# A change to a kernel

A Trainium2 kernel in raw Bass. Each change is traced through the code before it is run; then its result is given, and at the end why.

## The inputs

From the reference program:

~~~python
D_MODEL = 1024
BATCH = 1
SEQ = 512
DEPTH = 2
DEC_BATCH = 8
DEC_SEQ = 16
PAST_LEN = 1024
CHUNK = 64
N_HEADS = 16
HEAD_DIM = D_MODEL // N_HEADS
SB_BLOCK = 128
POOL_WINDOWS = (2, 4, 8, 16)
N_POOL_GROUPS = len(POOL_WINDOWS)
POOL_GROUP = D_MODEL // N_POOL_GROUPS
POOL_MAX = max(POOL_WINDOWS)
D_FF = ((8 * D_MODEL // 3 + 255) // 256) * 256
PLE_DIM = 256
N_POOL = (DEPTH + 1) // 2
N_SB = DEPTH // 2
ALPHA = (2.0 * DEPTH) ** 0.25
BETA = (8.0 * DEPTH) ** -0.25
LN_EPS = 1e-5
SB_SCALE = 1.0 / math.sqrt(HEAD_DIM)
kernel_name = "streaming_pool_stickbreak_hybrid"
_drawn_inputs = setup_inputs
def setup_inputs(seed: int = 0) -> dict:
    key = jax.random.key(seed)
    ks = jax.random.split(key, 20)
    nrm = jax.random.normal
    f32 = jnp.float32
    return {
        "x_prompt": nrm(ks[0], (BATCH, SEQ, D_MODEL), f32),
        "x_sample": nrm(ks[1], (DEC_BATCH, DEC_SEQ, D_MODEL), f32),
        "cache_k": nrm(ks[2], (N_SB, DEC_BATCH, PAST_LEN, N_HEADS, HEAD_DIM), f32),
        "cache_v": nrm(ks[3], (N_SB, DEC_BATCH, PAST_LEN, N_HEADS, HEAD_DIM), f32),
        "state_pool": nrm(ks[4], (N_POOL, DEC_BATCH, POOL_MAX - 1, D_MODEL), f32),
        "p_prompt": nrm(ks[5], (DEPTH, BATCH, SEQ, PLE_DIM), f32),
        "p_sample": nrm(ks[6], (DEPTH, DEC_BATCH, DEC_SEQ, PLE_DIM), f32),
        "ln_g": 1.0 + 0.02 * nrm(ks[7], (DEPTH, 4, D_MODEL), f32),
        "ln_b": 0.02 * nrm(ks[8], (DEPTH, 4, D_MODEL), f32),
        "ffn_w1": nrm(ks[9], (DEPTH, 2, D_MODEL, D_FF), f32) * D_MODEL ** -0.5,
        "ffn_w3": nrm(ks[10], (DEPTH, 2, D_MODEL, D_FF), f32) * D_MODEL ** -0.5,
        "ffn_w2": nrm(ks[11], (DEPTH, 2, D_FF, D_MODEL), f32) * (D_FF ** -0.5 * BETA),
        "pool_w": nrm(ks[12], (N_POOL, N_POOL_GROUPS, POOL_GROUP, POOL_GROUP), f32) * (POOL_GROUP ** -0.5 * BETA),
        "pool_scale": 1.0 + 0.02 * nrm(ks[13], (N_POOL, D_MODEL), f32),
        "sb_w_in": nrm(ks[14], (N_SB, D_MODEL, 3 * D_MODEL), f32) * D_MODEL ** -0.5,
        "sb_w_out": nrm(ks[15], (N_SB, D_MODEL, D_MODEL), f32) * (D_MODEL ** -0.5 * BETA),
        "ple_w_gate": nrm(ks[16], (DEPTH, D_MODEL, D_MODEL), f32) * D_MODEL ** -0.5,
        "ple_b_gate": 0.02 * nrm(ks[17], (DEPTH, D_MODEL), f32),
        "ple_w_proj": nrm(ks[18], (DEPTH, PLE_DIM, D_MODEL), f32) * (PLE_DIM ** -0.5 * BETA),
    }
def setup_inputs(seed=0):
    import zlib
    import numpy as np
    out = dict(_drawn_inputs(seed))
    spreads = {}
    factors = {'pool_scale': 23.673, 'ple_b_gate': 27.28}
    for name, (base, spread) in spreads.items():
        noise = np.random.default_rng([zlib.crc32(name.encode()), seed]).standard_normal(out[name].shape)
        drawn = base * np.exp(spread * noise) if base else spread * noise
        out[name] = __import__('jax').numpy.asarray(drawn.astype(out[name].dtype))
    for name, factor in factors.items():
        out[name] = (out[name] * factor).astype(out[name].dtype)
    return out
~~~

## The kernel

This version passes the check below. Parts that the changes do not touch are left out, as marked.

~~~python
from contextlib import ExitStack
import concourse.bass as bass
from concourse import mybir
P = 128
D_MODEL = 1024
SEQ = 512
DEPTH = 2
DEC_BATCH = 8
DEC_SEQ = 16
PAST = 1024
HEADS = 16
HEAD_DIM = D_MODEL // HEADS
WINDOWS = (2, 4, 8, 16)
PREV = max(WINDOWS) - 1
# ... lines 15 to 20 left out
TOKENS = SEQ + DEC_BATCH * DEC_SEQ
TILES = TOKENS // P
PROMPT_TILES = SEQ // P
HALF = TOKENS // 2
# ... lines 25 to 27 left out
PAIRS = HEADS // 2
SLOT = 12
EXT = PREV + SEQ + DEC_BATCH * (PREV + DEC_SEQ)
SEG = PREV + DEC_SEQ
KEY_BLOCKS = PAST // P
F32 = mybir.dt.float32
F32R = mybir.dt.float32r
I32 = mybir.dt.int32
# ... lines 36 to 49 stand in the diff
        self.n, self.half, self.pairs, self.then = n, half, pairs, then
        self.base = {}
        self.landed = 0
        self.after = None
def plan_stages():
    stages = []
    def add(kind, chunks=(0, 0), **more):
# ... lines 57 to 62 left out
    for layer in range(DEPTH):
        pool = layer % 2 == 0
        last = layer == DEPTH - 1
# ... lines 66 to 85 left out
        after = [s for s in stages[stages.index(st) + 1:] if s.chunks[0]]
        st.after = after[0].chunks if after else None
# ... lines 88 to 118 left out
def streaming_trunk(nc, x_prompt, x_sample, cache_k, cache_v, state_pool, p_prompt, p_sample, ln_g, ln_b, ffn_w1,
# ... lines 120 to 125 left out
    with ExitStack() as ctx:
        def sb(name, shape, dt=F32):
            return ctx.enter_context(nc.sbuf_tensor(name, shape, dt))
        def sem(name):
            return ctx.enter_context(nc.semaphore(name))
# ... lines 131 to 135 left out
        act = sb("act", [P, TOKENS])
        ident = sb("ident", [P, P])
        ident_r = sb("ident_r", [P, P], F32R)
        neg_tri = sb("neg_tri", [P, P])
        neg_ones = sb("neg_ones", [P, P])
        mask_f = sb("mask_f", [P, 2, P])
# ... lines 142 to 148 stand in the diff
        rstd = sb("rstd", [P, TILES])
        gate_b = sb("gate_b", [P, DEPTH, DC])
        scale_p = sb("scale_p", [P, DC])
        at_xt = ctx.enter_context(nc.sbuf_tensor("region_xt", [P, 2 * DC * TOKENS], F32))
        at_gb = ctx.enter_context(nc.sbuf_tensor("region_gb", [P, 2 * D_MODEL], F32))
        arena_bytes = 76288
        at_arena = ctx.enter_context(nc.sbuf_tensor("region_arena", [P, arena_bytes // 4], F32))
        sizes = {at_xt.name: 8 * DC * TOKENS, at_gb.name: 8 * D_MODEL, at_arena.name: arena_bytes}
        used = {}
        def place(where, name, shape, dt=F32, at=None):
            nbytes = 4
            for n in shape[1:]:
                nbytes *= n
            start = used.get(where.name, 0) if at is None else at
            used[where.name] = start + nbytes
            assert used[where.name] <= sizes[where.name], (name, used[where.name], sizes[where.name])
            base = nc.lookup_mls(where.name).memorylocations[0].addr
            return nc.alloc_sbuf_tensor_at(name, shape, dt, offset=base + start)
# ... lines 167 to 172 left out
        b_b = place(at_gb, "b_b", [P, D_MODEL])
        q_t = place(at_gb, "q_t", [P, TOKENS], at=0)
        k_t = place(at_gb, "k_t", [P, TOKENS])
        k_tok = place(at_gb, "k_tok", [P, TILES, P])
        h_hi = place(at_arena, "h_hi", [P, FH, TOKENS], F32R)
        h_lo = place(at_arena, "h_lo", [P, FH, TOKENS], F32R)
# ... lines 179 to 194 stand in the diff
        const_step = sem("const_step")
        const_r = sem("const_r")
        x_loaded = sem("x_loaded")
# ... lines 198 to 231 left out
        k_loaded = [sem("k_loaded0"), sem("k_loaded1")]
        v_loaded = [sem("v_loaded0"), sem("v_loaded1")]
        aux_full = [sem("aux_full_a"), sem("aux_full_v")]
        aux_free = [sem("aux_free_a"), sem("aux_free_v")]
        q_blk_zero = sem("q_blk_zero")
        q_blk_done = sem("q_blk_done")
        z_full = sem("z_full")
# ... lines 239 to 245 stand in the diff
        ot_act = sem("ot_act")
        ot_dve = sem("ot_dve")
        kv_stored = sem("kv_stored")
# ... lines 249 to 252 left out
        def block_source(st, s, i):
# ... lines 254 to 269 left out
            col = bass.ds(i * P, P)
# ... lines 271 to 285 left out
        kc = cache_k[0].rearrange("b (k p) h d -> p b k (h d)", p=P)
        vc = cache_v[0].rearrange("b (k p) h d -> p b k (h d)", p=P)
        def attend_pool(pool, st):
            after(pool, evac_dve, st.base["evac_dve"])
            pool.memset(q_blk[:], 0.0).then_inc(q_blk_zero, 1)
            k_out = new_k_prompt[0, 0].rearrange("(t p) h d -> p t (h d)", p=P)
            v_out = new_v_prompt[0, 0].rearrange("(t p) h d -> p t (h d)", p=P)
            ks_out = new_k_sample[0].rearrange("b s h d -> (b s) (h d)")
# ... lines 294 to 318 stand in the diff
            b = st.base
            def mm(out, w, xx, start=False):
# ... lines 321 to 328 stand in the diff
                aux_wait(i, 1)
                for n, (s, chunks) in enumerate(parts):
                    for half in range(2):
                        ins = products(s, chunks, moving(xt_hi), moving(xt_lo), (6, 7), first=(n == 0),
                                       last=(n == len(parts) - 1), only=(half,))
                        if n == len(parts) - 1:
                            ins.then_inc(aux_full[half], 1)
            def project_q(i):
# ... lines 337 to 339 left out
            def project_v(i):
                pe.wait_ge(w_split, b["w"] + 2 * i + 2)
                project(i, [(0, [(8 + c, c) for c in range(4)]), (1, [(c, 4 + c) for c in range(4)])])
            def project_k(i):
# ... lines 344 to 350 stand in the diff
                ins.then_inc(aux_full[0], 1)
                aux_wait(i, 1)
                pe.transpose(ps[:, 7, 0:P], src[:, SEQ:], ident[:]).then_inc(aux_full[1], 1)
# ... lines 354 to 367 stand in the diff
                    z = ps[:, u % 4, :]
                    if UNITS[u][0] == "p":
                        _, h, part = UNITS[u]
                        rows = slice(HEAD_DIM * h, HEAD_DIM * (h + 1))
                        blocks = {0: [(3, 0, 0), (2, P, 0), (4, 3 * P, 1)], 1: [(1, 0, 0)], 2: [(0, 0, 0)]}[part]
                        first = True
                        for kb, at, mask in blocks:
                            stop = TOKENS if kb == 4 else SEQ
                            n = stop - kb * P
                            mm(z[:, at:at + n], k_t[rows, kb * P:(kb + 1) * P], q_t[rows, kb * P:stop], start=first)
                            ins = mm(z[:, at:at + P], ident_r[:], mask_r[:, mask, :])
                            first = False
                    else:
# ... lines 381 to 399 stand in the diff
                        ins = mm(z[:, 0:n], neg_tri[:], sp[:, at:at + n])
                        kb3, kb2, kb1 = sp[:, 0:P], sp[:, P:3 * P], sp[:, 512:896]
                        later = {0: [(2 * P, 3 * P, kb3)], 1: [(P, 3 * P, kb2), (2 * P, 3 * P, kb3)],
                                 2: [(P, 4 * P, kb1), (2 * P, 4 * P, kb2), (3 * P, 4 * P, kb3)]}[part]
                        for lo, hi, src in later:
# ... lines 405 to 419 stand in the diff
                    if UNITS[u][0] == "p":
                        _, h, part = UNITS[u]
                        rows = slice(HEAD_DIM * h, HEAD_DIM * (h + 1))
                        v = lambda kb: v_tok[:, kb, rows]
                        if part == 0:
                            mm(ps[rows, 4, 3 * P:4 * P], v(3), w[:, 0:P], start=True)
                            mm(ps[rows, 4, 2 * P:4 * P], v(2), w[:, P:3 * P])
                            ins = mm(ps[rows, 5, 0:P], v(4), w[:, 3 * P:4 * P], start=True)
                        elif part == 1:
                            ins = mm(ps[rows, 4, P:4 * P], v(1), w[:, 0:3 * P])
                        else:
                            ins = mm(ps[rows, 4, :], v(0), w)
# ... lines 432 to 453 stand in the diff
                        values(u - 4)
                    if u in fill and not last:
                        fill[u](i + 1)
# ... lines 457 to 462 stand in the diff
            to_tokens(0, v_t, 2)
            to_tokens(0, k_t, 3)
            pair_of_heads(0, False, False)
            with pe.Fori(1, PAIRS - 1) as i:
                pair_of_heads(i, True, False)
            pair_of_heads(PAIRS - 1, True, True)
        block = ctx.enter_context(nc.Block())
        @block.sync
        def _(sp):
            for t in range(PROMPT_TILES):
                sp.dma_start(x[:, t, :], xp[:, t, :]).then_inc(x_loaded, 16)
            sp.dma_start(x[:, PROMPT_TILES, :], xs).then_inc(x_loaded, 16)
            def load_blocks(st, i, wait=True):
                for s in range(2):
                    if wait:
                        sp.wait_ge(w_split, st.base["w"] + 2 * i + s - 1)
                    for c0, n, src in block_source(st, s, i):
                        sp.dma_start(w_raw[:, s, c0:c0 + n, :], src).then_inc(w_loaded[s], 16)
# ... lines 481 to 498 stand in the diff
                if st.kind != "attention":
                    if st.base["w"] == 0:
                        load_blocks(st, 0, wait=False)
                    with sp.Fori(1 if st.base["w"] == 0 else 0, iterations(st)) as i:
# ... lines 503 to 516 left out
        def _(pool):
# ... lines 518 to 526 left out
            def load_gb(st):
                for dst, src in ((g_b, ln_g), (b_b, ln_b)):
                    row = src[st.layer, st.n:st.n + 1, :]
                    pool.dma_start(dst[:, :], row.broadcast_to([P, D_MODEL])).then_inc(gb_loaded, 16)
# ... lines 531 to 536 left out
            load_p(0)
            pool.memset(ident[:], 0.0)
# ... lines 539 to 545 stand in the diff
            link(pool.affine_select(out=ident[:], in_=ident[:], compare_op=ALU.not_equal, fill=1.0, base=0,
                                    pattern=[[-1, P]], channel_multiplier=1))
            link(pool.affine_select(out=neg_tri[:], in_=neg_tri[:], compare_op=ALU.is_ge, fill=0.0, base=0,
                                    pattern=[[-1, P]], channel_multiplier=1))
            link(pool.affine_select(out=mask_f[:], in_=mask_f[:], compare_op=ALU.is_gt, fill=MASKED, base=0,
                                    pattern=[[0, 2], [1, P]], channel_multiplier=-1))
            own = mask_f[:, 1, :].rearrange("p (b s) -> p b s", s=DEC_SEQ)
# ... lines 553 to 555 left out
            for st in stages:
# ... lines 557 to 576 left out
                    pool.dma_start(state_t[:, :], state_pool[0].rearrange("b r d -> (b r) d")).then_inc(state_loaded, 16)
                    pool.memset(ext[:, :, 0:PREV], 0.0).then_inc(ext_zero, 1)
# ... lines 579 to 585 stand in the diff
            pool.wait_ge(pool_stored, 16 * (1 + DEC_BATCH))
            pool.wait_ge(kv_stored, 64 * PAIRS)
            pool.wait_ge(y_stored, 32)
        @block.scalar
        def _(se):
            def cvt(st, n, s, landed_at):
                k = st.chunks[s]
                se.wait_ge(w_loaded[s], landed_at)
                se.activation(w_hi[:, s, 0:k, :], w_raw[:, s, 0:k, :], ACT.Copy).then_inc(w_hi_done, 1)
# ... lines 595 to 601 left out
            first = next(s for s in stages if s.chunks[0])
            for st in stages:
                b = st.base
                if st.kind == "norm":
                    for t in range(TILES + 1):
# ... lines 607 to 609 left out
                        if t >= 1 and st.then != "none":
# ... lines 611 to 614 left out
                            if st.then == "split":
                                se.activation(xt_hi[:, :, n * P:(n + 1) * P],
                                              tile.rearrange("p (c t) -> p c t", t=P), ACT.Copy).then_inc(x_hi_done, 1)
                            elif n < PROMPT_TILES:
                                se.activation(ext[:, :, PREV + n * P:PREV + (n + 1) * P],
                                              tile.rearrange("p (c t) -> p c t", t=P), ACT.Copy).then_inc(x_hi_done, 1)
                            else:
                                for q in range(2):
                                    cc = slice(4 * q, 4 * q + 4)
                                    own = ext[:, cc, PREV + SEQ:].rearrange("p c (b s) -> p c b s", s=SEG)
# ... lines 625 to 631 left out
                elif st.kind == "window":
                    se.wait_ge(state_full, 1)
                    for q in range(2):
                        own = ext[:, 4 * q:4 * q + 4, PREV + SEQ:].rearrange("p c (b s) -> p c b s", s=SEG)
# ... lines 636 to 638 left out
                    for c in range(DC):
                        se.wait_ge(d_done, b["d_done"] + c + 1)
                        se.activation(h_hi[:, c, 0:SEQ], ext[:, c, PREV:PREV + SEQ], ACT.Copy)
                        own = ext[:, c, PREV + SEQ:].rearrange("p (b s) -> p b s", s=SEG)
                        se.activation(h_hi[:, c, SEQ:].rearrange("p (b s) -> p b s", s=DEC_SEQ), own[:, :, PREV:],
                                      ACT.Copy).then_inc(d_hi_done, 1)
                elif st.kind == "ple":
                    for c in range(PLE // P):
                        se.wait_ge(pt_full, b["pt_full"] + c + 1)
                        se.activation(p_hi[:, c, :], ps[:, 4 + 2 * c:6 + 2 * c, :].rearrange("p b n -> p (b n)")[:, 0:TOKENS],
                                      ACT.Copy).then_inc(pt_hi_done, 1)
                elif st.kind == "pair":
                    def pair(i, last):
# ... lines 652 to 657 left out
                        dst = act[:, :].rearrange("p (t n) -> p t n", t=2)
                        if st.what == "ffn":
                            se.activation(dst, gate, ACT.Silu).then_inc(act_done, 1)
# ... lines 661 to 664 left out
                        if st.what == "ffn":
                            se.wait_ge(prod_done, b["prod_done"] + i + 1)
                            se.activation(h_hi[:, bass.ds(i, 1), :], act[:, :].rearrange("p (a n) -> p a n", a=1),
                                          ACT.Copy).then_inc(h_hi_done, 1)
# ... lines 669 to 684 left out
                elif st.kind == "tile":
                    def tiles(i, last):
                        for s in range(2):
                            se.wait_ge(acc_full, b["acc_full"] + 2 * i + s + 1)
                            if st.half == 0:
                                src = ps[:, 4 + 2 * s:6 + 2 * s, 0:HALF]
                                dst = y_t[:, bass.ds(2 * i + s, 1), :].rearrange("p a (t n) -> p (a t) n", t=2)
                                if st.what == "pool":
                                    se.activation(dst, src, ACT.Copy, scale=scale_p[:, bass.ds(2 * i + s, 1)]).then_inc(evac_act, 1)
                                else:
                                    se.activation(dst, src, ACT.Copy, scale=0.5 if st.what == "down" else 1.0).then_inc(evac_act, 1)
                            next_cvt(st, i, s, last)
                    if st.what == "pool":
                        se.wait_ge(small_loaded, 32)
                    with se.Fori(0, DC // 2 - 1) as i:
                        tiles(i, False)
# ... lines 701 to 707 stand in the diff
                        se.activation(dst, src, ACT.Copy, scale=scale).then_inc(aux_free[0], 1)
                    def weights(i, u):
                        se.wait_ge(s_full, NU * i + u + 1)
# ... lines 711 to 717 stand in the diff
                                n = cols_of(u)
                                e = e_buf[:, u % 2, 0:n]
                                se.wait_ge(na_done, NU * i + u + 1)
                                se.activation(e, e, ACT.Exp).then_inc(el_done, 1)
                                se.wait_ge(el_done, 2 * (NU * i + u) + 1)
# ... lines 723 to 730 stand in the diff
                                next_cvt(st, i, u // 2 - 1, last)
                            if u == NU - 1 and not last:
                                aux(i + 1, 0, q_t[:, 0:HALF], SCALE, HALF)
                            if u == NU and not last:
                                aux(i + 1, 1, v_t[:, 0:HALF], 1.0, HALF)
# ... lines 736 to 741 stand in the diff
                        if not last:
                            aux(i + 1, 3, v_tok[:, 0:4, :], tiled=True)
                            aux(i + 1, 4, k_tok[:, 0:4, :], tiled=True)
                    se.preload_act_table_set("natural_log_exp_and_others")
                    aux(0, 0, q_t[:, 0:HALF], SCALE, HALF)
                    aux(0, 1, v_t[:, 0:HALF], 1.0, HALF)
                    aux(0, 2, k_t[:, 0:HALF], 1.0, HALF)
                    aux(0, 3, v_tok[:, 0:4, :], tiled=True)
# ... lines 750 to 753 left out
                    se.wait_ge(ot_dve, PAIRS)
                    for c in range(DC):
                        se.activation(xt_hi[:, c, :], o_t[:, c, :], ACT.Copy).then_inc(x_hi_done, 1)
# ... lines 757 to 759 left out
        def _(ve):
# ... lines 761 to 765 left out
            def cvt(n, s, k):
                ve.wait_ge(w_hi_done, n + 1)
                ve.tensor_tensor(w_lo[:, s, 0:k, :], w_raw[:, s, 0:k, :], w_hi[:, s, 0:k, :].bitcast(F32),
                                 ALU.subtract).then_inc(w_split, 1)
# ... lines 770 to 774 left out
            first = next(s for s in stages if s.chunks[0])
# ... lines 776 to 778 left out
            for st in stages:
                b = st.base
                if st.kind == "norm":
# ... lines 782 to 792 left out
                    def normalise(t):
# ... lines 794 to 799 left out
                        ve.scalar_tensor_tensor(x[:, t, :], x[:, t, :], rstd[:, t:t + 1], b_b[:, :],
                                                ALU.mult, ALU.add).then_inc(x_norm, 1)
                    def low(t):
# ... lines 803 to 805 left out
                        ve.tensor_tensor(xt_lo[:, :, cols],
                                         ps[:, bank:bank + 2, :].rearrange("p b (c t) -> p (b c) t", t=P),
                                         xt_hi[:, :, cols].bitcast(F32), ALU.subtract).then_inc(x_lo_done, 1)
                    if st.what == "norm" and stages[stages.index(st) - 1].kind == "tile" and st.n == 1 and st.layer == 0:
                        ve.wait_ge(pool_stored, 16 * (1 + DEC_BATCH))
# ... lines 811 to 820 left out
                elif st.kind == "window":
# ... lines 822 to 824 left out
                    def window(c):
# ... lines 826 to 837 left out
                        ve.scalar_tensor_tensor(ext[:, c, PREV:], src[:, PREV:EXT], 1.0 / w, ext[:, c, PREV:],
                                                ALU.mult, ALU.subtract).then_inc(d_done, 1)
                    def low(c):
# ... lines 841 to 843 left out
                        own = ext[:, c, PREV + SEQ:].rearrange("p (b s) -> p b s", s=SEG)
                        ve.tensor_tensor(h_lo[:, c, SEQ:].rearrange("p (b s) -> p b s", s=DEC_SEQ), own[:, :, PREV:],
                                         h_hi[:, c, SEQ:].bitcast(F32).rearrange("p (b s) -> p b s", s=DEC_SEQ),
                                         ALU.subtract).then_inc(d_lo_done, 1)
# ... lines 848 to 852 left out
                elif st.kind == "ple":
                    for c in range(PLE // P):
                        ve.wait_ge(pt_hi_done, b["pt_hi"] + c + 1)
                        ve.tensor_tensor(p_lo[:, c, :], ps[:, 4 + 2 * c:6 + 2 * c, :].rearrange("p b n -> p (b n)")[:, 0:TOKENS],
                                         p_hi[:, c, :].bitcast(F32), ALU.subtract).then_inc(pt_lo_done, 1)
                elif st.kind == "pair":
                    def pair(i, last):
# ... lines 860 to 864 left out
                        if st.what == "ffn":
                            ve.tensor_tensor(gate, gate, up, ALU.mult).then_inc(prod_done, 1)
                            ve.wait_ge(h_hi_done, b["h_hi"] + i + 1)
                            ve.tensor_tensor(h_lo[:, bass.ds(i, 1), :], act[:, :].rearrange("p (a n) -> p a n", a=1),
                                             h_hi[:, bass.ds(i, 1), :].bitcast(F32), ALU.subtract).then_inc(h_lo_done, 1)
# ... lines 870 to 876 left out
                elif st.kind == "tile":
                    def tiles(i, last):
                        for s in range(2):
                            if st.half == 1:
                                ve.wait_ge(acc_full, b["acc_full"] + 2 * i + s + 1)
                                dst = y_t[:, bass.ds(2 * i + s, 1), :].rearrange("p a (t n) -> p (a t) n", t=2)
                                ve.scalar_tensor_tensor(dst, ps[:, 4 + 2 * s:6 + 2 * s, 0:HALF], 0.5, dst,
                                                        ALU.mult, ALU.add).then_inc(evac_dve, 1)
                            next_cvt(st, i, s, last)
                    if st.half == 1:
                        after(ve, evac_act, b["evac_act"])
                    with ve.Fori(0, DC // 2 - 1) as i:
                        tiles(i, False)
# ... lines 890 to 896 stand in the diff
                        if scale:
                            ve.tensor_scalar(dst, src, scale, None, ALU.mult).then_inc(aux_free[1], 1)
                        else:
# ... lines 900 to 906 stand in the diff
                                           q_t[rows, SEQ:].rearrange("p (b s) -> p b s", s=DEC_SEQ)).then_inc(q_blk_done, 1)
                    def evac_tokens(i):
                        aux(i, 3, v_tok[:, 4, :], None, P)
                        aux(i, 4, k_tok[:, 4, :], None, P)
                    def pair_of_heads(i, last):
                        def neg_abs(u):
                            n = cols_of(u)
                            ve.wait_ge(z_full, NU * i + u + 1)
                            if u >= 2:
# ... lines 916 to 943 stand in the diff
                            evac_q(i + 1)
# ... lines 945 to 950 stand in the diff
                            past = ps[rows, 5, P:P + 2 * P].rearrange("p (b h s) -> p b h s", h=2, s=DEC_SEQ)[:, :, h, :]
                            ins = ve.tensor_tensor(dst, dst, past, ALU.add)
                        ins.then_inc(ot_dve, 1)
                        ve.wait_ge(kv_stored, 64 * i + 64)
                        if not last:
# ... lines 956 to 964 left out
                    for c in range(DC):
                        ve.wait_ge(x_hi_done, b["x_hi"] + c + 1)
                        ve.tensor_tensor(xt_lo[:, c, :], o_t[:, c, :], xt_hi[:, c, :].bitcast(F32),
                                         ALU.subtract).then_inc(x_lo_done, 1)
# ... lines 969 to 971 left out
        def _(pe):
# ... lines 973 to 986 left out
            for st in stages:
# ... lines 988 to 1034 left out
                elif st.kind == "pair":
# ... lines 1036 to 1038 left out
                    def pair(i, begun):
# ... lines 1040 to 1046 left out
                        own = (xt_hi, xt_lo) if st.what == "ffn" else (p_hi, p_lo)
                        products(1, same(st.chunks[1]), moving(own[0]), moving(own[1]), (2, 3)).then_inc(up_full, 1)
# ... lines 1049 to 1105 left out
~~~

## The check

Each version is built for the chip and then run in the instruction-level simulator with its race detector on. The run must end, and the outputs must be finite and agree with the reference within bounds. A version can fail by a data race, a semaphore race, a deadlock, NaN or inf, wrong values, a read of memory that it has not written, or a refusal by the build. The simulator fills memory that was never written with NaN and refuses most reads of bytes that still belong to an earlier tile. The race detector takes semaphore waits and drains, with what follows from them, as order. Queue order serves between TensorE's matmuls and transposes, except in the row-tile case below; on another engine it does not order a compute instruction's write after an earlier compute instruction's read, whatever the distance. It also counts as data races, when nothing orders them, two engines on one PSUM bank and 32-partition quadrant, reads included; two matmuls from different row tiles of one tiling mode into one bank and quadrant; and two Pool instructions in which different Q7 cores both read or both write the same 16 partitions, the cores being counted from each operand's start partition. A wait on an engine's compute instruction covers its earlier compute instructions. Most reads of SBUF or PSUM bytes last written under another tensor's name are refused, padding included.

## Change 1, to the kernel above

~~~diff
--- before.py
+++ after.py
@@ -36,14 +36,17 @@
 SIGN = -(1 << 31)
 ALU = mybir.AluOpType
 ACT = mybir.ActivationFunctionType
-UNITS = [("p", 0, 0), ("p", 1, 0), ("s", 0), ("p", 0, 1), ("s", 1), ("p", 1, 1), ("s", 2), ("p", 0, 2), ("s", 3),
-         ("p", 1, 2)]
+UNITS = [("p", 0, 0), ("p", 1, 0), ("p", 0, 1), ("s", 0), ("p", 1, 1), ("s", 1), ("p", 0, 2), ("s", 2), ("p", 1, 2),
+         ("s", 3)]
 NU = len(UNITS)
 SAMPLE_AT = [u for u, unit in enumerate(UNITS) if unit[0] == "s"]
 PART_AT = (0, 512, 896)
 PART_COLS = (512, 384, 512)
-AUX = 13
-RSTEPS = KEY_BLOCKS + 1
+SB = 4
+AUX = (13, 14)
+TOTALS_USE = 7
+def keys_uses(which, su):
+    return 5 + 2 * (su + 1) + (1 if which == 1 and su else 0)
 class Stage:
     def __init__(self, kind, chunks=(0, 0), what="", layer=0, n=0, half=0, pairs=0, then=""):
         self.kind, self.chunks, self.what, self.layer = kind, chunks, what, layer
@@ -142,7 +145,7 @@
         mask_r = sb("mask_r", [P, 2, P], F32R)
         rcp = sb("rcp", [P, PREV])
         eps = sb("eps", [P, 1])
-        zero = sb("zero", [P, 2, DEC_SEQ])
+        one = sb("one", [P, 1])
         stats = sb("stats", [P, TILES, 12])
         mv = sb("mv", [P, TILES, 2])
         std = sb("std", [P, TILES])
@@ -179,16 +182,18 @@
         p_tok = place(at_arena, "p_tok", [P, TILES, PLE])
         p_hi = place(at_arena, "p_hi", [P, PLE // P, TOKENS], F32R)
         p_lo = place(at_arena, "p_lo", [P, PLE // P, TOKENS], F32R)
-        k_raw = place(at_arena, "k_raw", [P, 2, 2, KEY_BLOCKS, P], at=0)
-        v_raw = place(at_arena, "v_raw", [P, 2, 2, KEY_BLOCKS, P])
-        kc_t = place(at_arena, "kc_t", [P, 2, KEY_BLOCKS, P])
+        k_raw = place(at_arena, "k_raw", [P, 2, SB, SB, P], at=0)
+        v_raw = place(at_arena, "v_raw", [P, 2, SB, SB, P])
+        kc_t = place(at_arena, "kc_t", [P, SB, SB, P])
         sp_p = place(at_arena, "sp_p", [P, 2, sum(PART_COLS)])
-        sp_s = place(at_arena, "sp_s", [P, 2, 2, KEY_BLOCKS, 2, DEC_SEQ])
-        r_sum = place(at_arena, "r_sum", [P, 2, 2, KEY_BLOCKS, 2, DEC_SEQ])
+        relu_s = place(at_arena, "relu_s", [P, 2, 512])
+        s_sum = place(at_arena, "s_sum", [P, 2, 512])
+        total = place(at_arena, "total", [P, 2])
         e_buf = place(at_arena, "e_buf", [P, 2, 512])
         wt = place(at_arena, "wt", [P, 3, 512])
         q_blk = place(at_arena, "q_blk", [P, DEC_BATCH, 2, DEC_SEQ])
         v_tok = place(at_arena, "v_tok", [P, TILES, P])
+        o_past = place(at_arena, "o_past", [P, 2, P])
         v_t = act
         o_t = y_t
         ps = ctx.enter_context(nc.psum_tensor("ps", [P, 8, 512], F32))
@@ -239,7 +244,11 @@
         na_done = sem("na_done")
         el_done = sem("el_done")
         sp_done = sem("sp_done")
-        r_step = sem("r_step")
+        relu_done = sem("relu_done")
+        arg_done = sem("arg_done")
+        w_rows_done = sem("w_rows_done")
+        past_saved = sem("past_saved")
+        past_full = sem("past_full")
         s_full = sem("s_full")
         wt_done = sem("wt_done")
         pv_done = sem("pv_done")
@@ -294,25 +303,12 @@
             vs_out = new_v_sample[0].rearrange("b s h d -> (b s) (h d)")
             with pool.Fori(0, PAIRS) as i:
                 col = bass.ds(i * P, P)
-                pool.wait_ge(aux_free[0], AUX * i + 5)
-                pool.wait_ge(aux_free[1], AUX * i + 5)
+                pool.wait_ge(aux_free[0], AUX[0] * i + 5)
+                pool.wait_ge(aux_free[1], AUX[1] * i + 5)
                 pool.dma_start(k_out[:, :, col], k_tok[:, 0:PROMPT_TILES, :]).then_inc(kv_stored, 16)
                 pool.dma_start(ks_out[:, col], k_tok[:, PROMPT_TILES, :]).then_inc(kv_stored, 16)
                 pool.dma_start(v_out[:, :, col], v_tok[:, 0:PROMPT_TILES, :]).then_inc(kv_stored, 16)
                 pool.dma_start(vs_out[:, col], v_tok[:, PROMPT_TILES, :]).then_inc(kv_stored, 16)
-                for su in range(4):
-                    slot = su % 2
-                    at = i * 4 * RSTEPS + su * RSTEPS
-                    pool.wait_ge(sp_done, NU * i + SAMPLE_AT[su] + 1)
-                    for h in range(2):
-                        own = sp_p[:, h, 384 + 2 * su * DEC_SEQ:384 + 2 * (su + 1) * DEC_SEQ]
-                        pool.tensor_tensor(r_sum[:, slot, :, KEY_BLOCKS - 1, h, :],
-                                           own.rearrange("p (b s) -> p b s", s=DEC_SEQ), zero[:, :, :],
-                                           ALU.add).then_inc(r_step, 1)
-                    for n, kb in enumerate(range(KEY_BLOCKS - 2, -1, -1)):
-                        pool.wait_ge(r_step, at + 2 + n)
-                        pool.tensor_tensor(r_sum[:, slot, :, kb], r_sum[:, slot, :, kb + 1],
-                                           sp_s[:, slot, :, kb + 1], ALU.add).then_inc(r_step, 1)
         def cols_of(u):
             return PART_COLS[UNITS[u][2]] if UNITS[u][0] == "p" else 512
         def attend(pe, st, products, moving):
@@ -321,8 +317,8 @@
                 return pe.matmul(out, w, xx, start=start, stop=True, skip_group_check=True)
             uses = [0, 0]
             def aux_wait(i, which):
-                if not isinstance(i, int) or AUX * i + uses[which]:
-                    pe.wait_ge(aux_free[which], AUX * i + uses[which])
+                if not isinstance(i, int) or AUX[which] * i + uses[which]:
+                    pe.wait_ge(aux_free[which], AUX[which] * i + uses[which])
                 uses[which] += 1
             def project(i, parts):
                 aux_wait(i, 0)
@@ -344,7 +340,7 @@
                 project(i, [(1, [(4 + c, c) for c in range(8)])])
             def to_tokens(i, src, evacuated):
                 for which in range(2):
-                    pe.wait_ge(aux_free[which], AUX * i + evacuated)
+                    pe.wait_ge(aux_free[which], AUX[which] * i + evacuated)
                 aux_wait(i, 0)
                 for t in range(PROMPT_TILES):
                     ins = pe.transpose(ps[:, 6, t * P:(t + 1) * P], src[:, t * P:(t + 1) * P], ident[:])
@@ -354,14 +350,21 @@
             def pair_of_heads(i, begun, last):
                 def cached_keys(su):
                     slot = su % 2
-                    pe.wait_ge(k_loaded[slot], 64 * i + 32 * (su // 2) + 32)
-                    for b2 in range(2):
-                        for which in range(2):
-                            aux_wait(i, which)
-                            for j in range(4):
-                                ins = pe.transpose(ps[:, 6 + which, j * P:(j + 1) * P],
-                                                   k_raw[:, slot, b2, 4 * which + j, :], ident[:])
-                            ins.then_inc(aux_full[which], 1)
+                    pe.wait_ge(k_loaded[slot], 128 * i + 64 * (su // 2) + 64)
+                    for j in range(SB):
+                        which = j % 2
+                        aux_wait(i, which)
+                        for kb in range(SB):
+                            ins = pe.transpose(ps[:, 6 + which, kb * P:(kb + 1) * P], k_raw[:, slot, j, kb, :], ident[:])
+                        ins.then_inc(aux_full[which], 1)
+                def own_totals():
+                    pe.wait_ge(sp_done, NU * i + 2)
+                    aux_wait(i, 1)
+                    for b8 in range(DEC_BATCH):
+                        g, j = divmod(b8, SB)
+                        ins = mm(ps[32 * j:32 * (j + 1), 7, g:g + 1],
+                                 sp_p[:, :, 3 * P + b8 * DEC_SEQ:3 * P + (b8 + 1) * DEC_SEQ], one[:, 0:1], start=True)
+                    ins.then_inc(aux_full[1], 1)
                 def scores(u):
                     if u >= 4:
                         pe.wait_ge(wt_done, NU * i + u - 3)
@@ -381,19 +384,16 @@
                         su = UNITS[u][1]
                         pe.wait_ge(q_blk_done, 2 * i + 2)
                         for which in range(2):
-                            pe.wait_ge(aux_free[which], AUX * i + 5 + 2 * su + 2)
-                        first = True
-                        for b2 in range(2):
-                            for kb in range(KEY_BLOCKS):
-                                at = (b2 * KEY_BLOCKS + kb) * 2 * DEC_SEQ
-                                ins = mm(z[:, at:at + 2 * DEC_SEQ], kc_t[:, b2, kb, :],
-                                         q_blk[:, 2 * su + b2].rearrange("p h s -> p (h s)"), start=first)
-                                first = False
+                            pe.wait_ge(aux_free[which], AUX[which] * i + keys_uses(which, su))
+                        for j in range(SB):
+                            ins = mm(ps[32 * j:32 * (j + 1), u % 4, :],
+                                     q_blk[:, SB * (su // 2) + j].rearrange("p h s -> p (h s)"),
+                                     kc_t[:, j].rearrange("p k n -> p (k n)"), start=True)
                     ins.then_inc(z_full, 1)
                 def suffix(u):
-                    pe.wait_ge(sp_done, NU * i + u + 1)
                     z = ps[:, u % 4, :]
                     if UNITS[u][0] == "p":
+                        pe.wait_ge(sp_done, NU * i + u + 1)
                         _, h, part = UNITS[u]
                         sp = sp_p[:, h, :]
                         at, n = PART_AT[part], PART_COLS[part]
@@ -405,15 +405,15 @@
                             ins = mm(z[:, lo:hi], neg_ones[:], src)
                     else:
                         su = UNITS[u][1]
-                        mm(z, neg_tri[:], sp_s[:, su % 2].rearrange("p b k h s -> p (b k h s)"))
-                        pe.wait_ge(r_step, i * 4 * RSTEPS + (su + 1) * RSTEPS)
-                        ins = mm(z, neg_ones[:], r_sum[:, su % 2].rearrange("p b k h s -> p (b k h s)"))
+                        pe.wait_ge(w_rows_done, 4 * i + su + 1)
+                        for kb in range(SB):
+                            ins = pe.transpose(z[:, kb * P:(kb + 1) * P], relu_s[:, su % 2, kb * P:(kb + 1) * P], ident[:])
                     ins.then_inc(s_full, 1)
                 def values(u):
                     pe.wait_ge(wt_done, NU * i + u + 1)
                     if u == 0:
                         for which in range(2):
-                            pe.wait_ge(aux_free[which], AUX * i + 4)
+                            pe.wait_ge(aux_free[which], AUX[which] * i + 4)
                         if begun:
                             pe.wait_ge(ot_dve, i)
                     w = wt[:, u % 3, :]
@@ -432,22 +432,24 @@
                     else:
                         su = UNITS[u][1]
                         slot = su % 2
-                        pe.wait_ge(v_loaded[slot], 64 * i + 32 * (su // 2) + 32)
-                        for b2 in range(2):
-                            out = ps[:, 5, P + (2 * su + b2) * 2 * DEC_SEQ:P + (2 * su + b2 + 1) * 2 * DEC_SEQ]
-                            for kb in range(KEY_BLOCKS):
-                                at = (b2 * KEY_BLOCKS + kb) * 2 * DEC_SEQ
-                                ins = mm(out, v_raw[:, slot, b2, kb, :], w[:, at:at + 2 * DEC_SEQ])
+                        pe.wait_ge(v_loaded[slot], 128 * i + 64 * (su // 2) + 64)
+                        at = (1 + su // 2) * P
+                        for kb in range(SB):
+                            for j in range(SB):
+                                ins = mm(ps[32 * j:32 * (j + 1), 5, at:at + P], w[:, kb * P + 32 * j:kb * P + 32 * (j + 1)],
+                                         v_raw[:, slot, j, kb, :])
                     ins.then_inc(pv_done, 1)
                 fill = {NU - 1: project_q, NU: project_v, NU + 1: project_k}
                 for u in range(NU + 4):
                     if u < NU:
                         if u == 0:
                             for which in range(2):
-                                pe.wait_ge(aux_free[which], AUX * i + 3)
+                                pe.wait_ge(aux_free[which], AUX[which] * i + 3)
                         scores(u)
                     if u + 1 in SAMPLE_AT:
                         cached_keys(SAMPLE_AT.index(u + 1))
+                    if u == 3:
+                        own_totals()
                     if 2 <= u < NU + 2:
                         suffix(u - 2)
                     if u >= 4:
@@ -457,6 +459,10 @@
                 if not last:
                     to_tokens(i + 1, v_t, 2)
                     to_tokens(i + 1, k_t, 3)
+                pe.wait_ge(past_saved, i + 1)
+                for g in range(2):
+                    ins = pe.transpose(ps[:, 5, (1 + g) * P:(2 + g) * P], o_past[:, g, :], ident[:])
+                ins.then_inc(past_full, 1)
             project_q(0)
             project_v(0)
             project_k(0)
@@ -481,18 +487,19 @@
             def load_cache(i, su):
                 col = bass.ds(i * P, P)
                 slot = su % 2
+                blocks = slice(SB, 2 * SB) if su % 2 == 0 else slice(0, SB)
                 if su >= 2:
-                    sp.wait_ge(aux_full[1], AUX * i + 5 + 2 * (su - 1))
+                    sp.wait_ge(aux_full[1], AUX[1] * i + keys_uses(1, su - 2))
                 elif not isinstance(i, int) or i:
-                    sp.wait_ge(aux_full[1], AUX * i - AUX + 5 + 2 * (su + 3))
-                for b in range(2):
-                    sp.dma_start(k_raw[:, slot, b], kc[:, 2 * su + b, :, col]).then_inc(k_loaded[slot], 16)
+                    sp.wait_ge(aux_full[1], AUX[1] * i - AUX[1] + keys_uses(1, su + 2))
+                for j in range(SB):
+                    sp.dma_start(k_raw[:, slot, j], kc[:, SB * (su // 2) + j, blocks, col]).then_inc(k_loaded[slot], 16)
                 if su >= 2:
                     sp.wait_ge(pv_done, NU * i + SAMPLE_AT[su - 2] + 1)
                 elif not isinstance(i, int) or i:
                     sp.wait_ge(pv_done, NU * i - NU + SAMPLE_AT[su + 2] + 1)
-                for b in range(2):
-                    sp.dma_start(v_raw[:, slot, b], vc[:, 2 * su + b, :, col]).then_inc(v_loaded[slot], 16)
+                for j in range(SB):
+                    sp.dma_start(v_raw[:, slot, j], vc[:, SB * (su // 2) + j, blocks, col]).then_inc(v_loaded[slot], 16)
             for st in stages:
                 if not st.chunks[0]:
                     continue
@@ -539,7 +546,7 @@
             pool.memset(neg_tri[:], -1.0)
             pool.memset(neg_ones[:], -1.0)
             pool.memset(eps[:], EPS)
-            pool.memset(zero[:], 0.0)
+            pool.memset(one[:], 1.0)
             for t in range(PREV):
                 pool.memset(rcp[:, t:t + 1], 1.0 / (t + 1))
             link(pool.memset(mask_f[:], 0.0))
@@ -579,7 +586,6 @@
                 if st.kind == "attention":
                     attend_pool(pool, st)
                     pool.wait_ge(kv_stored, 64 * PAIRS)
-                    pool.wait_ge(r_step, 4 * RSTEPS * PAIRS)
                     pool.wait_ge(ot_dve, PAIRS)
                     load_gb(norms[norm_index])
                     load_p(1)
@@ -701,7 +707,7 @@
                     tiles(DC // 2 - 1, True)
                 elif st.kind == "attention":
                     def aux(i, m, dst, scale=1.0, cols=512, tiled=False):
-                        se.wait_ge(aux_full[0], AUX * i + m + 1)
+                        se.wait_ge(aux_full[0], AUX[0] * i + m + 1)
                         src = ps[:, 6, 0:cols]
                         if tiled:
                             src = src.rearrange("p (t n) -> p t n", n=P)
@@ -711,7 +717,8 @@
                         if u >= 3:
                             se.wait_ge(pv_done, NU * i + u - 2)
                         n = cols_of(u)
-                        se.activation(wt[:, u % 3, 0:n], ps[:, u % 4, 0:n], ACT.Exp).then_inc(wt_done, 1)
+                        func = ACT.Exp if UNITS[u][0] == "p" else ACT.Copy
+                        se.activation(wt[:, u % 3, 0:n], ps[:, u % 4, 0:n], func).then_inc(wt_done, 1)
                     def pair_of_heads(i, last):
                         for u in range(NU + 2):
                             if u < NU:
@@ -723,8 +730,12 @@
                                 se.activation(e, e, ACT.Ln, bias=1.0).then_inc(el_done, 1)
                             if u + 1 in SAMPLE_AT:
                                 su = SAMPLE_AT.index(u + 1)
-                                for b2 in range(2):
-                                    aux(i, 5 + 2 * su + b2, kc_t[:, b2, 0:4, :], tiled=True)
+                                for j in (0, 2):
+                                    aux(i, 5 + 2 * su + j // 2, kc_t[:, j], tiled=True)
+                            if u - 1 in SAMPLE_AT:
+                                su = SAMPLE_AT.index(u - 1)
+                                se.wait_ge(arg_done, 4 * i + su + 1)
+                                se.activation(relu_s[:, su % 2, :], relu_s[:, su % 2, :], ACT.Exp).then_inc(w_rows_done, 1)
                             if u >= 2:
                                 weights(i, u - 2)
                             if u in (2, 4) and not last:
@@ -736,6 +747,8 @@
                         if not last:
                             aux(i + 1, 2, k_t[:, 0:HALF], 1.0, HALF)
                         se.wait_ge(pv_done, NU * i + NU)
+                        se.activation(o_past[:, :, :], ps[:, 5, P:3 * P].rearrange("p (g n) -> p g n", g=2),
+                                      ACT.Copy).then_inc(past_saved, 1)
                         se.activation(o_t[:, bass.ds(i, 1), 0:SEQ], ps[:, 4:5, :], ACT.Copy)
                         se.activation(o_t[:, bass.ds(i, 1), SEQ:], ps[:, 5:6, 0:P], ACT.Copy).then_inc(ot_act, 1)
                         se.wait_ge(kv_stored, 64 * i + 64)
@@ -890,7 +903,7 @@
                     tiles(DC // 2 - 1, True)
                 elif st.kind == "attention":
                     def aux(i, m, dst, scale=None, cols=512, tiled=False):
-                        ve.wait_ge(aux_full[1], AUX * i + m + 1)
+                        ve.wait_ge(aux_full[1], AUX[1] * i + m + 1)
                         src = ps[:, 7, 0:cols]
                         if tiled:
                             src = src.rearrange("p (t n) -> p t n", n=P)
@@ -900,7 +913,7 @@
                             ve.tensor_copy(dst, src).then_inc(aux_free[1], 1)
                     def evac_q(i):
                         aux(i, 0, q_t[:, HALF:], SCALE, HALF)
-                        ve.wait_ge(aux_free[1], AUX * i + 1)
+                        ve.wait_ge(aux_free[1], AUX[1] * i + 1)
                         for h in range(2):
                             rows = slice(HEAD_DIM * h, HEAD_DIM * (h + 1))
                             ve.tensor_copy(q_blk[rows, :, h, :],
@@ -916,28 +929,48 @@
                                 ve.wait_ge(sp_done, NU * i + u - 1)
                             ve.tensor_scalar(e_buf[:, u % 2, 0:n].bitcast(I32), ps[:, u % 4, 0:n].bitcast(I32), SIGN, None,
                                              ALU.bitwise_or).then_inc(na_done, 1)
+                            if UNITS[u][0] == "s":
+                                su = UNITS[u][1]
+                                if su >= 2:
+                                    ve.wait_ge(s_full, NU * i + SAMPLE_AT[su - 2] + 1)
+                                ve.tensor_scalar(relu_s[:, su % 2, :], ps[:, u % 4, :], 0.0, None,
+                                                 ALU.max).then_inc(relu_done, 1)
                         def softplus(u):
                             n = cols_of(u)
                             ve.wait_ge(el_done, 2 * (NU * i + u) + 2)
-                            if UNITS[u][0] == "p":
-                                at = PART_AT[UNITS[u][2]]
-                                dst = sp_p[:, UNITS[u][1], at:at + n]
-                            else:
-                                su = UNITS[u][1]
-                                if su >= 2:
-                                    ve.wait_ge(s_full, NU * i + SAMPLE_AT[su - 2] + 1)
-                                dst = sp_s[:, su % 2].rearrange("p b k h s -> p (b k h s)")
+                            at = PART_AT[UNITS[u][2]]
+                            dst = sp_p[:, UNITS[u][1], at:at + n]
                             ve.scalar_tensor_tensor(dst, ps[:, u % 4, 0:n], 0.0, e_buf[:, u % 2, 0:n],
                                                     ALU.max, ALU.add).then_inc(sp_done, 1)
+                        def suffix(u):
+                            su = UNITS[u][1]
+                            slot = su % 2
+                            ve.wait_ge(el_done, 2 * (NU * i + u) + 2)
+                            ve.wait_ge(relu_done, 4 * i + su + 1)
+                            if su == 0:
+                                ve.wait_ge(aux_free[1], AUX[1] * i + TOTALS_USE + 1)
+                            else:
+                                ve.wait_ge(arg_done, 4 * i + su)
+                            start = s_sum[:, 0, 0:1] if slot else total[:, su // 2:su // 2 + 1]
+                            ve.tensor_tensor_scan(s_sum[:, slot, ::-1], e_buf[:, u % 2, ::-1], relu_s[:, slot, ::-1], start,
+                                                  ALU.add, ALU.add).then_inc(sp_done, 1)
+                            ve.wait_ge(sp_done, NU * i + u + 1)
+                            ve.tensor_tensor(relu_s[:, slot, :], ps[:, u % 4, :], s_sum[:, slot, :],
+                                             ALU.subtract).then_inc(arg_done, 1)
                         neg_abs(0)
                         for u in range(NU):
                             if u + 1 in SAMPLE_AT:
                                 su = SAMPLE_AT.index(u + 1)
-                                for b2 in range(2):
-                                    aux(i, 5 + 2 * su + b2, kc_t[:, b2, 4:8, :], tiled=True)
+                                for j in (1, 3):
+                                    aux(i, keys_uses(1, su) - 2 + j // 2, kc_t[:, j], tiled=True)
+                            if u == 3:
+                                aux(i, TOTALS_USE, total[:, :], None, 2)
                             if u + 1 < NU:
                                 neg_abs(u + 1)
-                            softplus(u)
+                            if UNITS[u][0] == "p":
+                                softplus(u)
+                            else:
+                                suffix(u)
                             if u in (2, 4) and not last:
                                 next_cvt(st, i, u // 2 - 1, last)
                         if not last:
@@ -945,6 +978,7 @@
                             aux(i + 1, 1, v_t[:, HALF:], None, HALF)
                             aux(i + 1, 2, k_t[:, HALF:], None, HALF)
                         ve.wait_ge(ot_act, i + 1)
+                        ve.wait_ge(past_full, i + 1)
                         for h in range(2):
                             rows = slice(HEAD_DIM * h, HEAD_DIM * (h + 1))
                             dst = o_t[rows, bass.ds(i, 1), SEQ:].rearrange("p a (b s) -> p (a b) s", s=DEC_SEQ)
~~~

### Trace

1. The diff, hunk by hunk.
- `UNITS` is reordered, so `SAMPLE_AT` becomes [3, 5, 7, 9]. `AUX` becomes (13, 14), with `SB`, `TOTALS_USE` and `keys_uses` new.
- `zero` becomes `one`. Arena: `k_raw`, `v_raw`, `kc_t` reshaped; `sp_s`, `r_sum` replaced by `relu_s`, `s_sum`, `total`; `o_past` added.
- Semaphore `r_step` goes; `relu_done`, `arg_done`, `w_rows_done`, `past_saved`, `past_full` come.
- Pool: the running sums and their waits go.
- TensorE: `cached_keys` by batch, `own_totals` in bank 7, scores and values in column tiles, suffix by transposes, closing transposes into bank 5.
- SP: `load_cache` loads four batches and half the key blocks.
- ScalarE: Copy for sample weights, an in-place Exp on `relu_s`, `o_past` from bank 5.
- VectorE: relu, scan, subtraction, `total` evacuation, a wait on `past_full`.

2. Space, in bytes per partition: 16384 + 16384 + 8192 + 11264 + 4096 + 4096 + 8 + 4096 + 6144 + 1024 + 2560 + 1024 = 75272. The arena holds 76288, so `place` asserts nothing.

3. Are the auxiliary counts right? Bank 6: five uses before the units, then two for each of four sample units, 13. Bank 7: 5 + 8 + 1 for the totals, 14. In bank 7, su 0 takes uses 5 and 6, totals use 7, su 1 uses 8 and 9. `keys_uses(1, 1)` is 5 + 4 + 1 = 10, and VectorE uses `10 - 2 + j // 2` = 8, 9. For su 3 it gives 14, the last. Counts agree.

4. Does `own_totals` read finished data? It runs at u = 3 after `pe.wait_ge(sp_done, NU * i + 2)`, which covers units 0 and 1, both part 0 of the two heads; `sp_p` columns 384:512 hold the own keys. The output is 32 rows in quadrant j, column g. The second `start=True` in a quadrant clears bits, not data, so column 0 survives. `one` is a [P, 1] fp32 memset to 1.0 in the Pool prologue.

5. Scan arithmetic: state = (e + state) + relu, run backwards, gives the inclusive sum of softplus. Even su starts from `total[:, su // 2]` with blocks 4..7; odd su starts from `s_sum[:, 0, 0:1]` with blocks 0..3. `ve.wait_ge(arg_done, 4 * i + su)` orders the odd start after the earlier scan, since that subtraction waited on `sp_done`. The argument z minus that sum matches the inclusive `neg_tri` of the prompt path.

6. Values in bank 5: units 0 and 1 issue `ps[rows, 5, 0:P]` with `start=True`, over rows 0:64 and 64:128. In all four quadrants of bank 5 the columns P:3P have clear bits, so the first sample product on each quadrant and column block overwrites and later ones add. Each output sits in its own column tile with K = 128, so there is one row tile.

7. Does the early pipeline of pair 0 move? `scores(3)` needs `keys_uses(which, 0)` = 7; VectorE copies uses 5 and 6 at its u = 2, before `neg_abs(3)`. `scores(4)` needs `wt_done` 1, from ScalarE at u = 2, after `suffix(0)` of TensorE at u = 2. ScalarE's Exp at u = 4 needs `arg_done` 1, which VectorE gives at u = 3 after `neg_abs(4)`, whose `z_full` 5 is already reachable. `cached_keys(1)` at u = 4 feeds both evacuators. No cycle here.

8. The end of pair 0 on TensorE, with `last` False. The order is `to_tokens(1, v_t, 2)`, `to_tokens(1, k_t, 3)`, `pe.wait_ge(past_saved, 1)`, two transposes, `past_full` += 1. What do the two calls wait for? Counting the next pair's uses from 0, three projections make `uses` = [3, 3]. The line that restarts the count is left out, but these thresholds are only reachable with a restart, as step 3's totals equal `AUX`. The `v_t` call waits for `aux_free[1]` >= 14 + 3 = 17. The `k_t` call then executes `aux_wait(i, 1)` with uses 4 and waits for `aux_free[1]` >= 14 + 4 = 18.

9. Who makes the 18th increment? VectorE in pair 0: 5 from the prologue, 9 in the units, total 14. Then the block under `if not last` runs `evac_q(1)`, `aux(1, 1, ...)`, `aux(1, 2, ...)`, reaching 17. The next lines are `ve.wait_ge(ot_act, i + 1)` and `ve.wait_ge(past_full, i + 1)`. Use 3, `aux(i, 3, v_tok[:, 4, :], None, P)`, belongs to `evac_tokens`; no call for pair 1 is printed before this wait, and the span from `neg_abs(0)` to it is shown whole. It can only follow, in lines 956 to 964 after `ve.wait_ge(kv_stored, 64 * i + 64)`.

10. Can ScalarE make up the difference? It raises `aux_free[0]`, not `aux_free[1]`. Its own part goes through: `pv_done` 10 is reached, `past_saved` 1 and `ot_act` 1 are raised, `kv_stored` 64 comes from Pool, whose waits are the fifth uses of pair 0, and bank 6 use 3 is copied. TensorE still stands at `aux_free[1]` >= 18.

11. So TensorE waits at 18 for VectorE's copy of bank 7, VectorE waits for `past_full` 1, and `past_full` is raised only after TensorE's wait. Both queues are in order, so neither can pass. This is a cycle at the end of the first pair, on every schedule.

12. A second place: in the last pair there is no `to_tokens`. ScalarE raises `past_saved` with the `o_past` copy, then reads `ps[:, 5:6, 0:P]`. TensorE waits only for `past_saved`, not `ot_act`, before transposing into bank 5. That is a matmul write against a ScalarE read in one bank and all quadrants, and the Trainium skill's page "PSUM — Partial Sum Buffer" calls it a collision even at disjoint columns. It would be a data race, but pair 7 comes after pair 0.

13. Layout after the closing transposes: column P + 32·b + 16·h + s, as VectorE's `(b h s)` view expects. No wrong value arises there.

14. Ranking: the cycle of step 11 is certain and is met in pair 0; the bank 5 race of step 12 needs the last pair, which is never reached. The forecast is a deadlock between TensorE's `aux_wait` in `to_tokens(1, k_t, 3)` and VectorE's `past_full` wait.

Verdict before the run: it deadlocks (chance of passing: 3 in 100).

### Result

The version was refused by the build.

~~~text
AssertionError: SBUF tensor e_buf_72 offset=211176 not aligned to 32
  line 1137, in kernel: streaming_trunk(nc, *args)
  line 192, in streaming_trunk: e_buf = place(at_arena, "e_buf", [P, 2, 512])
  line 169, in place: return nc.alloc_sbuf_tensor_at(name, shape, dt, offset=base + start)
~~~

## Trying a fix

The message says that `e_buf` lands at 211176, which is 6599 * 32 + 8. `place` adds the exact byte counts and rounds nothing. The change's `total`, `[P, 2]` in fp32, takes 8 bytes between `s_sum` and `e_buf`; the other arena tensors printed around it are multiples of 32. Step 2 added the 8 and checked only the capacity. `wt`, `q_blk`, `v_tok` and `o_past` would fail likewise. Placing `total` last starts each of them on 32 without extra bytes. Behind this stand steps 11 and 12: TensorE must raise `past_full` before `to_tokens`, since VectorE's third auxiliary copy likely follows that wait, and must wait for `ot_act` before it writes bank 5, which ScalarE still reads after `past_saved`.

~~~diff
--- before.py
+++ after.py
@@ -189,5 +189,4 @@
         relu_s = place(at_arena, "relu_s", [P, 2, 512])
         s_sum = place(at_arena, "s_sum", [P, 2, 512])
-        total = place(at_arena, "total", [P, 2])
         e_buf = place(at_arena, "e_buf", [P, 2, 512])
         wt = place(at_arena, "wt", [P, 3, 512])
@@ -195,4 +194,5 @@
         v_tok = place(at_arena, "v_tok", [P, TILES, P])
         o_past = place(at_arena, "o_past", [P, 2, P])
+        total = place(at_arena, "total", [P, 2])
         v_t = act
         o_t = y_t
@@ -457,11 +457,12 @@
                     if u in fill and not last:
                         fill[u](i + 1)
+                pe.wait_ge(past_saved, i + 1)
+                pe.wait_ge(ot_act, i + 1)
+                for g in range(2):
+                    ins = pe.transpose(ps[:, 5, (1 + g) * P:(2 + g) * P], o_past[:, g, :], ident[:])
+                ins.then_inc(past_full, 1)
                 if not last:
                     to_tokens(i + 1, v_t, 2)
                     to_tokens(i + 1, k_t, 3)
-                pe.wait_ge(past_saved, i + 1)
-                for g in range(2):
-                    ins = pe.transpose(ps[:, 5, (1 + g) * P:(2 + g) * P], o_past[:, g, :], ident[:])
-                ins.then_inc(past_full, 1)
             project_q(0)
             project_v(0)
~~~

With `total` last, it starts at 75264 of 76288 and every printed placement starts on 32. ScalarE reaches `ot_act` from `pv_done` and the three projections, all issued before the moved transposes, so the new wait closes no cycle; VectorE then passes `past_full` and can serve `to_tokens`. The auxiliary counts stay as they were. The risk is a fault not yet reached by the build, such as the reversed slices of the scan or the order of loads in left-out SP lines. Chance of passing: 66 in 100.

The patched version was refused by the build.

~~~text
AssertionError: matmul: the stationary operand (lhsT) lowers to [[2816, 128], [1408, 2], [1, 16]], which must be a [K, M] pattern with exactly one free dimension (got 3 dims including the partition dim); slice or rearrange lhsT so its free dims merge (the compiler back end: "RHS AP can only have one free dimension")
  line 472, in attend: pair_of_heads(0, False, False)
  line 452, in pair_of_heads: own_totals()
  line 365, in own_totals: ins = mm(ps[32 * j:32 * (j + 1), 7, g:g + 1],
  line 317, in mm: return pe.matmul(out, w, xx, start=start, stop=True, skip_group_check=True)
~~~

### A second try, on top of the first

The first fault is gone: the arena is placed and the build reaches `own_totals`, where another fault, hidden until now, stops it. The message's 2816 is the row of `sp_p`, 2 * 1408 columns; 1408 is the step between heads and 16 is `DEC_SEQ`. The slice `sp_p[:, :, ...]` takes 16 columns of each head, 1408 apart, so its free dimensions cannot merge, and a stationary operand may have only one. The change's `own_totals` brought this in. The repair must keep row 16 * h + s in quadrant j without a 16-row start. A contiguous copy needs 1024 bytes, and 1016 are left. Instead, a 32-column slice of head 1 fills the quadrant, its last 16 rows right; then head 0's 16 columns overwrite the first 16 rows. The other printed stationary slices merge.

~~~diff
--- before.py
+++ after.py
@@ -363,6 +363,9 @@
                     for b8 in range(DEC_BATCH):
                         g, j = divmod(b8, SB)
-                        ins = mm(ps[32 * j:32 * (j + 1), 7, g:g + 1],
-                                 sp_p[:, :, 3 * P + b8 * DEC_SEQ:3 * P + (b8 + 1) * DEC_SEQ], one[:, 0:1], start=True)
+                        at = 3 * P + b8 * DEC_SEQ
+                        mm(ps[32 * j:32 * (j + 1), 7, g:g + 1], sp_p[:, 1, at - DEC_SEQ:at + DEC_SEQ], one[:, 0:1],
+                           start=True)
+                        ins = mm(ps[32 * j:32 * j + DEC_SEQ, 7, g:g + 1], sp_p[:, 0, at:at + DEC_SEQ], one[:, 0:1],
+                                 start=True)
                     ins.then_inc(aux_full[1], 1)
                 def scores(u):
~~~

Both slices have one free dimension and both outputs start on a quadrant. The second `start=True` clears written-bits, not data, so head 1's rows and column 0 survive. The lowest column read is 368, inside part 0, which `sp_done` covers. The count of bank 7 uses and the space total do not change. The risk is a fault that only the run can show, in the scan's values, in the order of the loads, or as a race. Chance of passing: 74 in 100.

The patched version passed the check.

The pass confirms both build repairs; the moved transposes and the `ot_act` wait were not tested alone, and no chip ran the patched version. The patch cures the two faults that the build reported. Given up: the first `to_tokens` call can no longer overlap ScalarE's copies out of banks 4 and 5. The wait on `past_saved` is now redundant. "third auxiliary copy" is false: use 3 is the fourth, its place guessed from left-out lines. Neither "must" is strict: VectorE could serve `to_tokens` before it waits for `past_full`, and ScalarE could copy `o_past` last. `place` still rounds nothing.

## Why change 1 failed

Called as `place` calls it, `nc.alloc_sbuf_tensor_at` must be given a start at a multiple of 32, as the message puts it, and `place` passes the running sum as it is. Before the change each size printed in the attention layout was a multiple of 32, so every start was legal without rounding.

The second fault has its own rule: a stationary operand is a [K, M] pattern with one free dimension. The message names no such limit for the moving operand or the output. Before the change the sums over keys took `neg_tri` or `neg_ones` as the stationary operand and the softplus columns as the moving one, and `q_blk` entered as a moving operand too. `own_totals` made the columns of two heads stationary. They can merge only if head 1 follows head 0 without a gap, as in `q_blk`; in `sp_p` the rest of the head's row lies between them.

The trace in hindsight. Step 2 went wrong. It added the sizes correctly to 75272, with the `8` in plain sight, and closed with "so `place` asserts nothing". The capacity assert of `place` does hold, but the step never asked whether each start was a legal offset for `nc.alloc_sbuf_tensor_at`, which `place` calls. `total` and `e_buf` start 8 bytes apart, so they cannot both be 32-byte aligned whatever the base.

Step 4 checked the waits, the output rows and the bits of `own_totals`, but not the shape of its stationary operand, which the build refused once the arena was placed.

Step 14 and the verdict forecast a deadlock met in pair 0; the build refused the version before any wait could run. The cycle of steps 8 to 11 was never run, as no program with it was built. It is likely real, though it rests on the place of `evac_tokens` in left-out lines. The patched version cannot meet it, because TensorE raises `past_full` before both `to_tokens` calls. The bank 5 race of step 12 was not run either; the patched version orders those transposes after ScalarE's read by the wait on `ot_act`.

To carry over. When a change places or resizes a tensor in a hand-packed SBUF region, check its start and every following start against the 32-byte alignment as well as the sum against the region's size. A helper that only accumulates sizes passes an 8-byte tensor's misalignment on to the next placement. When a slice becomes a matmul's stationary operand, check also that its free dimensions merge into one.
